# A change to a kernel

A Trainium2 kernel in raw Bass. Each change is traced through the code before it is run; then its result is given, and at the end why.

## The inputs

From the reference program:

~~~python
D_MODEL = 1024
BATCH = 1
SEQ = 128
DEPTH = 2
DEC_BATCH = 1
DEC_SEQ = 512
PAST_LEN = 128
GRID_W = 64
N_MIXERS = 2
RET_HEADS = 4
RET_DK = 256
RET_DV = 512
RET_CHUNK = 128
MLA_HEADS = 8
MLA_Q_RANK = 512
MLA_KV_RANK = 256
MLA_NOPE = 128
MLA_ROPE = 64
MLA_V = 128
ROPE_BASE = 10000.0
ATTN_BLOCK = 128
N_EXPERTS = 16
N_GROUPS = 4
EXPERTS_PER_GROUP = N_EXPERTS // N_GROUPS
TOP_K = 2
GROUP_SCORE_K = 2
EXPERT_FF = 256
EPS = 1e-6
kernel_name = "hybrid_retention_mla_moe_diffusion_step"
F32 = jnp.float32
~~~

The reference program's inputs, by name, type and shape:

~~~text
x_prompt: float32 [1, 128, 1024]
x_sample: float32 [1, 512, 1024]
state_ret_fwd: float32 [1, 1, 4, 256, 512]
state_ret_bwd: float32 [1, 1, 4, 256, 512]
cache_mla_ckv: float32 [1, 1, 128, 256]
cache_mla_kpe: float32 [1, 1, 128, 64]
c: float32 [1, 1024]
c_ctx: float32 [1024]
w_ada: float32 [2, 1024, 6144]
b_ada: float32 [2, 6144]
norm1: float32 [2, 1024]
norm2: float32 [2, 1024]
norm_final: float32 [1024]
ret_w_in: float32 [1, 1024, 8192]
ret_decay: float32 [1, 2, 4]
ret_gn: float32 [1, 2, 2048]
ret_w_out: float32 [1, 2048, 1024]
mla_w_in: float32 [1, 1024, 832]
mla_q_norm: float32 [1, 512]
mla_kv_norm: float32 [1, 256]
mla_w_uq: float32 [1, 512, 1536]
mla_w_uk: float32 [1, 256, 8, 128]
mla_w_uv: float32 [1, 256, 8, 128]
mla_w_o: float32 [1, 1024, 1024]
w_router: float32 [1024, 16]
router_bias: float32 [16]
moe_w_gate: float32 [2, 16, 1024, 256]
moe_w_up: float32 [2, 16, 1024, 256]
moe_w_down: float32 [2, 16, 256, 1024]
~~~

## The kernel

This version passes the check below. Parts that the changes do not touch are left out, as marked.

~~~python
from contextlib import ExitStack
import numpy as np
import concourse.bass as bass
from concourse import mybir
F32 = mybir.dt.float32
I32 = mybir.dt.int32
ALU = mybir.AluOpType
ACT = mybir.ActivationFunctionType
AX = mybir.AxisListType
P = 128
D = 1024
KT = D // P
TS = 512
T = 640
NT = T // P
PT = NT - 1
EPS = 1e-6
RH, DK, DV = 4, 256, 512
MH, NOPE, ROPE, QR, KVR, VD = 8, 128, 64, 512, 256, 128
NE, NG, FF = 16, 4, 256
# ... lines 21 to 35 left out
PRE_SLOTS = (2, 3, 4, 1)
PRE = len(PRE_ORDER)
USES = 10
PROD = {name: i + 1 for i, name in enumerate(("P1", "PR", "P2", "P6", "P5", "P7", "P4", "P3"))}
# ... lines 40 to 45 stand in the diff
def use_base(h):
    return h * USES + PRE
def prod_no(h, f, name):
    return h * 16 + (f * 8 + PROD[name])
# ... lines 50 to 75 left out
        self.half = reg * (per // 2) + u // 2
# ... lines 77 to 81 left out
class Chain:
    def __init__(self, eng, sem):
        self.eng, self.sem, self.c = eng, sem, Count()
    def link(self, ins):
        ins.then_inc(self.sem, 1)
        self.eng.wait_ge(self.sem, self.c.next())
def build(nc, a, out):
    ctx = ExitStack()
    with ctx:
# ... lines 91 to 93 left out
        def S(name):
            if name not in sems:
                sems[name] = ctx.enter_context(nc.semaphore(name))
            return sems[name]
# ... lines 98 to 100 left out
        ident = sb("ident", [P, P])
        ones = sb("ones", [P, P])
        before = sb("before", [P, P])
# ... lines 104 to 107 left out
        mod = sb("mod", [P, 2, 48, 2])
# ... lines 109 to 113 left out
        pick16, pick2 = pick32[:, 0:NE], pick32[:, 0:2]
        spare = sb("spare", [P, 1])
        w_rt = sb("w_rt", [P, KT * NE + NE])
# ... lines 117 to 124 left out
        half = sb("half", [P, 1])
# ... lines 126 to 131 left out
        rs = sb("rs", [P, 8])
# ... lines 133 to 153 left out
        PSUM = ctx.enter_context(nc.psum_tensor("banks", [P, 8, 512], F32))
        bank = [PSUM[:, i, :] for i in range(8)]
        def banks(b, n):
            return PSUM[:, b:b + n, :].rearrange("p b n -> p (b n)")
# ... lines 158 to 164 left out
        def carve(sizes):
            views, at = {}, 0
# ... lines 167 to 193 left out
        X = {"A11": hT[:, 0:4, 0:256], "A12": hT[:, 4:8, 0:256], "A21": hT[:, 0:4, 256:512], "A22": hT[:, 4:8, 256:512],
# ... lines 195 to 213 left out
        M = carve([("rows", 6144), ("rt", 1200), ("h2", 2048), ("xg", 2048), ("xgT", 2048),
                   ("act", 512), ("actT", 512), ("ysb", 2048), ("gate2", 1024), ("last", 1024)])
        rows = M["rows"].rearrange("p (g c d) -> p g c d", g=3, c=2)
        rt = [M["rt"][:, 80 * i:80 * i + 80].rearrange("p (t e) -> p t e", t=NT) for i in range(12)]
        last_tok = M["h2"][:, 0:T]
        s_T = M["rt"][:, 0:T]
        rq = [M["rt"][:, 960 + 20 * i:980 + 20 * i] for i in range(12)]
# ... lines 221 to 226 stand in the diff
        xg = M["xg"].rearrange("p (b d) -> p b d", b=2)
        xgT = M["xgT"].rearrange("p (b k n) -> p b k n", b=2, k=KT)
        h2T = xgT
        gact = M["act"].rearrange("p (b f) -> p b f", b=2)
        gactT = M["actT"].rearrange("p (b j n) -> p b j n", b=2, j=2)
        ysb = M["ysb"].rearrange("p (b d) -> p b d", b=2)
        gate2 = M["gate2"]
        fin_row = M["last"]
        fin = M["xgT"].rearrange("p (b d) -> p b d", b=2)
        def expert_w(b):
            w = wr[:, b * 6144:(b + 1) * 6144]
            return (w[:, 0:4096].rearrange("p (k g f) -> p k g f", k=KT, g=2),
# ... lines 239 to 296 left out
        def tile_cols(t):
            return slice(t * P, (t + 1) * P)
# ... lines 299 to 305 left out
        def overflow(eng, l):
# ... lines 307 to 312 left out
            with eng.If(r > BLK):
# ... lines 314 to 331 left out
                with eng.Fori(0, NE) as e:
                    with eng.Fori(0, nb) as b:
# ... lines 334 to 378 left out
                        if who == "dve":
                            eng.wait_ge(S(f"ov_pe{l}"), n * 4 + 1)
                            nc.vector.tensor_copy(xgT[:, 0].rearrange("p k n -> p (k n)"), banks(0, 2)).then_inc(S(f"ov_ev{l}"), 1)
# ... lines 382 to 402 left out
        def _(sp):
# ... lines 404 to 424 left out
            def head_loads(h):
# ... lines 426 to 429 left out
                for off in (0, RH * DK):
                    at = off + h * DK
                    dst = ring8(0)[:, :, 0:DK] if off == 0 else ring8(0)[:, :, DK:2 * DK]
# ... lines 433 to 437 left out
                for s, off in ((1, 2 * RH * DK), (2, 2 * RH * DK + RH * DV), (3, 2 * RH * DK + 2 * RH * DV)):
# ... lines 439 to 446 left out
                    at = off + h * DV
# ... lines 448 to 456 left out
                else:
                    at = 2 * RH * DK + h * DV
# ... lines 459 to 478 left out
            def moe_loads(l):
# ... lines 480 to 499 left out
                for t in range(NT):
# ... lines 501 to 503 left out
                    sp.wait_ge(S("h2_ready"), l * NT + t + 1)
                    sp.dma_start(h2d[l][t * P:(t + 1) * P, :], h2b[:, t % 4, :])\
                        .then_inc(S("h2_out" if t else "h2_first"), 16)
                    sp.dma_start(acc[l][t * P:(t + 1) * P, :], x[:, t, :]).then_inc(S("acc_in"), 16)
                if l == 0:
                    sp.wait_ge(S("op_done"), 10 * RH)
                else:
                    sp.wait_ge(S("mo_done"), 10)
                    w_load(1, 1)
                    sp.dma_start(fin_row, a["norm_final"].partition_broadcast(P)).then_inc(S("misc_in"), 16)
# ... lines 514 to 535 left out
            sp.wait_ge(S("op_done"), 10 * RH + NT)
# ... lines 537 to 541 left out
            def pair_w(r):
                for j in range(2):
                    at = (2 * r + j) * 192
                    sp.dma_start(wq[:, r % 2, :, j * 128:j * 128 + 128], w_uq[:, :, at:at + 128]).then_inc(S(f"wq_full{r % 2}"), 16)
# ... lines 546 to 560 left out
            sp.dma_start(out[4][0, 0], ckvn[:, PT % 2, :]).then_inc(S("cache_out"), 16)
            sp.dma_start(out[5][0, 0], kr[:, PT % 2, 0:64]).then_inc(S("cache_out"), 16)
            moe_loads(1)
            x_back(1)
            for t in range(NT):
                sp.wait_ge(S("fin_ready"), t + 1)
                dst = out[0][0] if t == PT else out[1][0, t * P:(t + 1) * P, :]
                sp.dma_start(dst, fin[:, t % 2, :]).then_inc(S(f"fin_out{t % 2}"), 16)
# ... lines 569 to 572 left out
        def _(pool):
            g = nc.gpsimd
            g.memset(ident[:], 0.0).then_inc(S("gset"), 1)
            g.memset(ones[:], 1.0).then_inc(S("gset"), 1)
            g.memset(before[:], 1.0).then_inc(S("gset"), 1)
            g.memset(half[:], -0.5).then_inc(S("gset"), 1)
# ... lines 579 to 611 left out
            ch = Chain(pool, S("pool_step"))
            def rstd(n):
                for t in range(NT):
                    pool.wait_ge(S("sq"), n * NT + t + 1)
                    if n:
                        pool.wait_ge(S("used"), n * NT - NT + t + 1)
                    ch.link(g.tensor_scalar(rs[:, t:t + 1], ss[:, t:t + 1], 1.0 / D, EPS, ALU.mult, ALU.add))
                    g.tensor_tensor(rs[:, t:t + 1], rs[:, t:t + 1], half[:], ALU.pow).then_inc(S("rstd"), 1)
            rstd(0)
            def head(h, per):
# ... lines 622 to 636 left out
                for i in range(10):
                    pool.wait_ge(S("stats"), h * 10 + i + 1)
                    ch.link(g.tensor_tensor(rv[:, i % 2:i % 2 + 1], mv[:, i % 2, 1:2], epsc[:], ALU.add))
                    g.tensor_tensor(rv[:, i % 2:i % 2 + 1], rv[:, i % 2:i % 2 + 1], half[:], ALU.pow)\
# ... lines 641 to 647 left out
            with pool.Fori(1, RH) as h:
                ch.c.enter(h, 1, 10)
                head(h, 10)
            ch.c.leave(RH)
# ... lines 652 to 657 stand in the diff
                def gather(e):
                    b = e % 2
                    if e >= 2:
                        pool.wait_ge(S("tr_done"), l * NE + e - 1)
# ... lines 662 to 686 left out
            for t in range(NT):
# ... lines 688 to 692 left out
                g.tensor_tensor(rv[:, 0:1], rv[:, 0:1], half[:], ALU.pow).then_inc(S("lat_rstd"), 1)
                g.tensor_tensor(rv[:, 1:2], rv[:, 1:2], half[:], ALU.pow).then_inc(S("lat_rstd"), 1)
# ... lines 695 to 697 left out
        def _(pe):
            mmul, tpose = nc.tensor.matmul, nc.tensor.transpose
# ... lines 700 to 703 left out
            tpose(bank[7][:, P:P + 20], vraw2[:], ident[0:20, 0:20]).then_inc(S("rows_T"), 1)
# ... lines 705 to 723 left out
            def slice_of(h, panels_before, q, s):
                if q == 0:
                    pe.wait_ge(S("ada_act"), panels_before * 2)
# ... lines 727 to 734 left out
            def panel_T(panels_before):
                pe.wait_ge(S("ada_act"), panels_before * 2 + 1)
# ... lines 737 to 739 left out
            def chunk_sum(part, j):
                pre_bank_free(j)
                pe.wait_ge(S("proj_evac"), part + 1)
                for m in range(4):
                    mm = mmul(bank[j % 4][:, 2 * m:2 * m + 2], stage[:, tile_cols(m)], pick2, start=True, stop=True)
                mm.then_inc(S("proj_done"), 1)
            def norm_T(n, src, tiles=range(NT)):
                reuse = 4 if n == 0 else 1
                for t in tiles:
                    pe.wait_ge(S("used"), n * NT + t + 1)
                    if t >= reuse:
                        pe.wait_ge(S("hTa"), n * NT + t - reuse + 1)
                        pe.wait_ge(S("hTd"), n * NT + t - reuse + 1)
                    for k in range(KT):
                        mm = tpose(banks(T_BANK[n][t], 2)[:, tile_cols(k)], src[:, t % 2, tile_cols(k)], ident[:])
# ... lines 755 to 766 stand in the diff
                pe.wait_ge(S("hTa"), n * NT + t + 1)
# ... lines 768 to 779 stand in the diff
                pe.wait_ge(S("rt_copied"), l * (NT + 1) + t + 1)
                mmul(bank[R_BANK[l]][:, t * NE:(t + 1) * NE], s_T[:, tile_cols(t)], pick16, start=True, stop=True)\
                    .then_inc(S("rt_sum"), 1)
            pe.wait_ge(S("set_a"), 19)
            pe.wait_ge(S("pick2_set"), 3)
            for j, (kind, c) in enumerate(PRE_ORDER):
                if kind == "part":
                    chunk(j, PRE_SLOTS[c])
                else:
# ... lines 789 to 792 left out
            pe.wait_ge(S("hTa"), NT)
            pe.wait_ge(S("hTd"), NT)
            def out_proj(h, slot):
                def y_T(t):
# ... lines 797 to 802 left out
                    else:
                        pe.wait_ge(S("yt_evac"), h * NT - NT + t - 1)
# ... lines 805 to 808 left out
                for t in range(NT):
                    if t + 1 < NT:
                        y_T(t + 1)
                    pe.wait_ge(S("yt_evac"), h * NT - NT + t + 1)
# ... lines 813 to 815 left out
                    for hf in range(2):
                        if t:
                            pe.wait_ge(S("op_evac"), h * 10 - 10 + 2 * t + hf - 1)
# ... lines 819 to 823 left out
                    if isinstance(h, int):
                        if t == 1:
                            pe.wait_ge(S("proj_evac"), use_base(RH))
                            pe.wait_ge(S("misc_in"), 48)
# ... lines 828 to 831 left out
            def products(h, f, slot):
                first = isinstance(h, int)
                B = w_blocks(f, slot)
                def product(name, start):
                    dst = bank[BANK_OF[name]]
# ... lines 837 to 851 left out
                elif not first:
                    pe.wait_ge(S("ada_act"), h * 2 + 2)
# ... lines 854 to 877 left out
            def head(h):
# ... lines 879 to 892 left out
                if not first:
                    pe.wait_ge(S("yt_evac"), h * NT)
                for t in range(NT):
                    dst = bank[4][:, tile_cols(t)] if t < 4 else bank[5][:, 0:P]
# ... lines 897 to 910 left out
                if not first:
                    pe.wait_ge(S("op_evac"), h * 10)
# ... lines 913 to 949 left out
            def rows_T(l):
                pe.wait_ge(S("modB"), l + 1)
                tpose(bank[4][0:96, 0:P], mod[:, l].rearrange("p m c -> p (m c)"), ident[:]).then_inc(S("rows_T"), 1)
            head(0)
            pe.wait_ge(S("kd_ready"), NSS)
            rows_T(0)
            per = (5, 3, 1, 1, 0)
            with pe.Fori(1, RH) as h:
                for f, n in zip(full, per):
                    f.enter(h, 1, n)
                head(h)
# ... lines 961 to 973 stand in the diff
                mmul(bank[5][:, 0:NT * NE], before[:], flat, start=True, stop=False)
                for j in range(NT - 1):
# ... lines 976 to 981 stand in the diff
                    mm = mmul(bank[6][32 * g:32 * g + 32, P:2 * P], sent[:, q].rearrange("p o e -> p (o e)"), onehot[:, q, :],
                              start=(q < 4), stop=(q + 4 >= 2 * NT), tile_position=(0, 32 * g))
                mm.then_inc(S("rt_sum"), 1)
                pe.wait_ge(S("rt_copied"), (l + 1) * (NT + 1))
                mmul(bank[6][:, 0:32], sums_T, pick32[:], start=True, stop=True).then_inc(S("ids_mm"), 1)
                def gathered_T(e):
                    pe.wait_ge(S(f"gath{e.par}"), l * 128 + e.half * 16 + 16)
                    pe.wait_ge(S("xa"), l * NE + e.n)
                    pe.wait_ge(S("xd"), l * NE + e.n)
                    for k in range(KT):
                        mm = tpose(banks(0, 2)[:, tile_cols(k)], xg[:, e.par, tile_cols(k)], ident[:])
# ... lines 993 to 1002 left out
                def act_T(e):
                    pe.wait_ge(S("act"), l * NE + e.n + 1)
                    pe.wait_ge(S("actT"), l * NE + e.n)
                    for j in range(2):
                        mm = tpose(bank[3][:, tile_cols(j)], gact[:, e.par, tile_cols(j)], ident[:])
                    mm.then_inc(S("at_done"), 1)
                def down(e):
                    pe.wait_ge(S("actT"), l * NE + e.n + 1)
                    if not (isinstance(e.n, int) and e.n < 2):
                        pe.wait_ge(S("yd"), l * NE + e.n - 1)
                    for hf in range(2):
                        for j in range(2):
# ... lines 1015 to 1020 stand in the diff
                overflow(pe, l)
                pe.wait_ge(S("yd"), l * NE + NE)
                pe.wait_ge(S("pick2_set"), l + 4)
                for t in range(NT):
                    if t >= 3:
                        pe.wait_ge(S("x_add"), 10 * RH + l * NT + t - 2)
                    b0 = (4, 6, 2, 4, 6)[t]
                    for hf in range(2):
                        mm = mmul(bank[b0 + hf][:], last_tok[:, tile_cols(t)], ysb[:, 1, hf * 512:hf * 512 + 512],
# ... lines 1030 to 1047 left out
            def lat_T(t):
# ... lines 1049 to 1062 left out
                tpose(bank[b0 + 1][:, tile_cols(2)], kp, ident[:]).then_inc(S("lat_tr"), 1)
            def latent(t):
                pe.wait_ge(S("hTa"), 2 * NT + t + 1)
                pe.wait_ge(S("hTd"), 2 * NT + t + 1)
                if t == 0:
                    pe.wait_ge(S("mw_in"), 32)
                    pe.wait_ge(S("x_add"), 10 * RH + NT)
# ... lines 1070 to 1187 left out
            for t in range(NT):
# ... lines 1189 to 1192 left out
                for hf in range(2):
                    if t:
                        pe.wait_ge(S("mo_evac"), 2 * t + hf - 1)
# ... lines 1196 to 1205 left out
        def _(act):
            A_ = nc.scalar.activation
            ch = Chain(act, S("act_step"))
# ... lines 1209 to 1212 left out
            A_(cdec[:], lg[:], ACT.Exp, scale=float(P)).then_inc(S("set_a"), 1)
# ... lines 1214 to 1218 left out
            for c in range(8):
                A_(mask[:, c, :], dist[:, c // 4, :], ACT.Exp, scale=lg[:, c:c + 1]).then_inc(S("set_a"), 1)
            for c in range(8):
                A_(qdec[:, c, :], dist[:, 2 + c // 4, :], ACT.Exp, scale=lg[:, c:c + 1]).then_inc(S("set_a"), 1)
            act.wait_ge(S("rows_T"), 1)
            A_(cond[:, 0:16].rearrange("p (k c) -> p c k", c=2), bank[7][:, 112:128].rearrange("p (c k) -> p c k", c=2), ACT.Silu)\
                .then_inc(S("set_a"), 1)
            A_(vt1[:], bank[7][:, 0:P], ACT.Copy).then_inc(S("set_a"), 1)
            A_(vt2[:], bank[7][:, P:P + 20], ACT.Copy).then_inc(S("set_a"), 1)
            def square(n, t):
                if n == 0:
                    act.wait_ge(S(f"x_back{t}"), 16)
                elif n == 1:
                    act.wait_ge(S("x_add"), 10 * RH - 10 + 2 * t + 2)
                elif n == 3:
                    act.wait_ge(S("mx_add"), 2 * t + 2)
                else:
                    act.wait_ge(S("x_add"), 10 * RH + (n // 2 - 1) * NT + t + 1)
                if t:
                    act.wait_ge(S("sq"), n * NT + t)
                A_(junk[n], x[:, t, :], ACT.Square, accum_out=ss[:, t:t + 1]).then_inc(S("sq"), 1)
            def chunk_stage(n):
                act.wait_ge(S("proj_done"), n + 1)
                A_(stage[:], bank[n % 4], ACT.Copy).then_inc(S("proj_evac"), 1)
# ... lines 1243 to 1251 left out
            def panel_stage(slices):
                act.wait_ge(S("ada_done"), slices)
                A_(stage[:], bank[3], ACT.Copy).then_inc(S("ada_act"), 1)
            def panel_evac(l, panel, panels_before):
                act.wait_ge(S("ada_T"), panels_before + 1)
                dst = mod[:, l, 16 * panel:16 * panel + 16, :] if isinstance(panel, int) else mod[:, l, bass.ds(panel * 16, 16), :]
                src = bank[3].rearrange("p (m g r) -> p g m r", m=4, g=4)[:, :, :, 0:2]
                A_(dst.rearrange("p (g m) c -> p g m c", g=4), src, ACT.Copy).then_inc(S("ada_act"), 1)
            def norm_evac(n, l, t):
                c = 1 if t == PT else 0
                act.wait_ge(S("tr"), n * NT + t + 1)
# ... lines 1263 to 1265 left out
                for k in range(4):
                    ins = A_(hT[:, k, tile_cols(t)], src[:, tile_cols(k)], ACT.Identity,
                             scale=a1[:, l, k, c:c + 1], bias=mod[:, l, k, c:c + 1])
                ins.then_inc(S("hTa"), 1)
            def h2_evac(l, t):
# ... lines 1271 to 1277 stand in the diff
            for i in range(NT + 2):
                if i < NT:
                    square(0, i)
                if i >= 2:
                    norm_evac(0, 0, i - 2)
            def y_evac(h, t):
# ... lines 1284 to 1286 left out
                A_(yT[:, t % 2].rearrange("p j n -> p (j n)"), bank[4 + t % 2], ACT.Copy).then_inc(S("yt_evac"), 1)
            def product_copies(h, f):
# ... lines 1289 to 1291 left out
                A_(p1, bank[BANK_OF["P1"]], ACT.Copy).then_inc(S("st_a"), 1)
                act.wait_ge(S("st_mm"), prod_no(h, f, "PR"))
                if f == 0:
                    dst, src = qk4[:, :, :, TS:T], bank[3].rearrange("p (c j n) -> p c j n", c=2, j=2)
                else:
                    dst, src = vv[:, PT, :], bank[3]
                A_(dst, src, ACT.Copy).then_inc(S("st_a"), 1)
                act.wait_ge(S("st_mm"), prod_no(h, f, "P2"))
                A_(result(f, 0, 0), pair(bank[BANK_OF["P2"]]), ACT.Copy).then_inc(S("st_a"), 1)
# ... lines 1301 to 1335 left out
            def rows_evac(l):
                act.wait_ge(S("rows_T"), l + 2)
                if l:
                    act.wait_ge(S("rows_out0"), 16)
                A_(mod_rows[:], bank[4][0:96, 0:P], ACT.Copy).then_inc(S("set_a"), 1)
            head(0)
            rows_evac(0)
            with act.Fori(1, RH) as h:
                head(h)
            act.wait_ge(S("S_saved"), 32 * RH)
# ... lines 1346 to 1366 stand in the diff
                    act.wait_ge(S("tr_done"), l * NE + e.n + 1)
                    if not (isinstance(e.n, int) and e.n < 2):
                        act.wait_ge(S("gu_done"), l * NE + e.n - 1)
                    A_(xgT[:, e.par, 0:4, :].rearrange("p k n -> p (k n)"), bank[0], ACT.Copy).then_inc(S("xa"), 1)
# ... lines 1371 to 1373 left out
                def actT_evac(e):
                    act.wait_ge(S("at_done"), l * NE + e.n + 1)
                    A_(gactT[:, e.par].rearrange("p j n -> p (j n)"), bank[3][:, 0:FF], ACT.Copy).then_inc(S("actT"), 1)
# ... lines 1377 to 1391 left out
            def normalise(t):
                act.wait_ge(S("rstd"), 2 * NT + t + 1)
                if t >= 2:
                    act.wait_ge(S("tr"), 2 * NT + t - 1)
                A_(xn[1][:, t % 2, :], x[:, t, :], ACT.Copy, scale=rs[:, t:t + 1]).then_inc(S("used"), 1)
# ... lines 1397 to 1424 left out
            for kt in range(6):
                act.wait_ge(S("v_done"), 2 * kt + 1)
                A_(V[:, kt, 0:512], bank[4 + (2 * kt) % 4], ACT.Copy).then_inc(S("va"), 1)
            SCALE = (NOPE + ROPE) ** -0.5
            def head_evac(h):
                act.wait_ge(S("hp_done"), h.n * 4 + 1)
                A_(qnT[:, h.par, 0:TS], bank[1], ACT.Copy).then_inc(S("hp_a"), 1)
                act.wait_ge(S("hp_done"), h.n * 4 + 3)
                A_(knT[:, h.par, 0:512], bank[3], ACT.Copy).then_inc(S("hp_a"), 1)
# ... lines 1434 to 1441 left out
            def probT_evac(h, t):
# ... lines 1443 to 1447 left out
                A_(prT[:, gp].rearrange("p k n -> p (k n)")[:, 0:w], banks(4, 2)[:, 0:w], ACT.Copy).then_inc(S("pt_a"), 1)
# ... lines 1449 to 1465 left out
            def oT_evac(t):
                act.wait_ge(S("o_tr"), t + 1)
                if t >= 2:
                    act.wait_ge(S("mo_done"), 2 * t - 2)
                A_(oTb[:, t % 2, 0:4, :].rearrange("p k n -> p (k n)"), bank[2], ACT.Copy).then_inc(S("oTa"), 1)
# ... lines 1471 to 1479 stand in the diff
                    oT_evac(t + 2)
            moe(1)
            for t in range(NT):
                square(4, t)
        @block.vector
        def _(dve):
            v = nc.vector
            ch = Chain(dve, S("dve_step"))
            def cols2(ap, n):
                return ap.unsqueeze(2).to_broadcast([P, n, 2])
            def mod_first(l, hi):
                m = mod[:, l, 0:hi, :]
# ... lines 1492 to 1495 left out
            def mod_rest(l, lo):
# ... lines 1497 to 1500 left out
                v.scalar_tensor_tensor(out=m, in0=m, scalar=1.0, in1=cols2(vt2[:, 8 * l:8 * l + 8], 8),
                                       op0=ALU.add, op1=ALU.mult).then_inc(S("modB"), 1)
            def h_evac(n, l, t):
                c = 1 if t == PT else 0
                dve.wait_ge(S("tr"), n * NT + t + 1)
                dve.wait_ge(S("modA"), l + 1)
                src = bank[T_BANK[n][t] + 1]
                for k in range(4):
                    ins = v.tensor_scalar(hT[:, 4 + k, tile_cols(t)], src[:, tile_cols(k)], a1[:, l, 4 + k, c:c + 1],
                                          mod[:, l, 4 + k, c:c + 1], ALU.mult, ALU.add)
                ins.then_inc(S("hTd"), 1)
            def normalise(t):
                dve.wait_ge(S("rstd"), t + 1)
                if t >= 2:
# ... lines 1515 to 1527 stand in the diff
                dve.wait_ge(S("used"), n * NT + t + 1)
                v.tensor_tensor(hb, hb, rows[:, 1, c, :], ALU.add).then_inc(S("h2_ready"), 1)
            def h2_evac(l, t):
# ... lines 1531 to 1537 stand in the diff
            v.tensor_reduce(pick32[:], ident[:].rearrange("p (g c) -> p c g", g=4), AX.X, ALU.add)\
                .then_inc(S("pick2_set"), 1)
            dve.wait_ge(S("set_a"), 21)
            dve.wait_ge(S("proj_evac"), PRE)
            mod_first(0, 16)
# ... lines 1543 to 1548 left out
            def op_evac(h):
                for t in range(NT):
                    c = 1 if t == PT else 0
                    for hf in range(2):
                        n = h * 10 + (2 * t + hf - 10)
                        dve.wait_ge(S("op_done"), n + 1)
                        if t or hf:
                            dve.wait_ge(S("x_add"), n)
                        v.tensor_tensor(t1, bank[6 + hf], g1[0][:, c, hf * 512:hf * 512 + 512], ALU.mult).then_inc(S("op_evac"), 1)
                        dve.wait_ge(S("op_evac"), n + 1)
                        xs = x[:, t, hf * 512:hf * 512 + 512]
                        v.tensor_tensor(xs, xs, t1, ALU.add).then_inc(S("x_add"), 1)
# ... lines 1561 to 1567 stand in the diff
                    if name == "S1":
                        dve.wait_ge(S("hTa"), NT - 1)
                        dve.wait_ge(S("hTd"), NT - 1)
                    elif name == "S2":
                        dve.wait_ge(S("st_d"), 1)
                    elif name == "S4":
                        dve.wait_ge(S("st_d"), 2)
                    v.tensor_tensor(X[name], X[p_], X[q_], op).then_inc(S("st_d"), 1)
# ... lines 1576 to 1603 left out
            def head(h):
# ... lines 1605 to 1609 left out
                if not first:
                    op_evac(h)
                    dve.wait_ge(S("x_add"), h * 10)
                product_sums(h, 1, 1 if first else 0)
                dve.wait_ge(S("att_done"), h * 2 + 1)
                for r in range(2):
                    m = mask[:, r * 4 + h:r * 4 + h + 1, :] if first else mask[:, bass.ds(h + r * 4, 1), :]
                    v.tensor_tensor(attm[:, r, 0:4, :], bank[4].rearrange("p (t n) -> p t n", t=4),
                                    m.to_broadcast([P, 4, P]), ALU.mult).then_inc(S("attm"), 1)
# ... lines 1619 to 1632 left out
                for i, (t, r) in enumerate(STEPS):
                    if i in STATE_STEPS:
# ... lines 1635 to 1639 left out
                        else:
                            ins = v.scalar_tensor_tensor(out=s, in0=s, scalar=col(cdec, r), in1=banks(6, 2),
# ... lines 1642 to 1665 left out
            ch.link(v.tensor_scalar(R["mask"], R["mask"], DK ** -0.5, None, ALU.mult))
            ch.link(v.tensor_scalar(kdec[:], kdec[:], DK ** -0.5, None, ALU.mult))
            head(0)
            dve.wait_ge(S("ada_act"), 4)
            mod_rest(0, 16)
            dve.wait_ge(S("g1_in0"), 32)
            with dve.Fori(1, RH) as h:
                ch.c.enter(h, 1, 25)
                head(h)
            ch.c.leave(RH)
# ... lines 1676 to 1685 stand in the diff
                bc5 = lambda ap: ap.unsqueeze(1).to_broadcast([P, NT, NE])
                bce = lambda ap: ap.unsqueeze(2).to_broadcast([P, NT, NE])
                L = ch.link
                L(v.tensor_tensor(sbias, s, bc5(bias_row[:]), ALU.add))
# ... lines 1690 to 1696 left out
                b4 = lambda ap: ap.unsqueeze(2).to_broadcast([P, NT, NG])
# ... lines 1698 to 1732 left out
                v.tensor_tensor(onehot, row_no[:].unsqueeze(1).to_broadcast([P, 2 * NT, P]),
                                rank.unsqueeze(2).to_broadcast([P, 2 * NT, P]), ALU.is_equal).then_inc(S("onehot"), 1)
# ... lines 1735 to 1775 left out
                def y_evac(e):
                    dve.wait_ge(S("down_done"), l * NE + e.n + 1)
                    dve.wait_ge(S("gate2_set"), l * NE + e.n + 1)
                    if not (isinstance(e.n, int) and e.n < 2):
                        dve.wait_ge(S(f"y_out{e.par}"), l * (112 if e.par else 128) + e.half * 16)
                    v.tensor_tensor(ysb[:, e.par, :], banks(4 + 2 * e.par, 2), gate2, ALU.mult).then_inc(S("yd"), 1)
# ... lines 1782 to 1792 left out
                dve.wait_ge(S("h2_first"), 16 * l + 16)
# ... lines 1794 to 1804 left out
                for t in range(NT):
                    dve.wait_ge(S(f"x_back{t}"), 32 + 16 * l)
                    dve.wait_ge(S("op_done"), 10 * RH + l * NT + t + 1)
                    v.tensor_tensor(x[:, t, :], x[:, t, :], banks((4, 6, 2, 4, 6)[t], 2), ALU.add).then_inc(S("x_add"), 1)
# ... lines 1809 to 1814 left out
            def final(t):
                if t == 0:
                    dve.wait_ge(S("misc_in"), 64)
                dve.wait_ge(S("rstd"), 4 * NT + t + 1)
# ... lines 1819 to 1823 left out
            def latent(t):
# ... lines 1825 to 1834 left out
                for o in range(2):
                    ins = v.tensor_tensor(m[:, :, o, :], kp[:, :, 1 - o, :], sn[:, :, o, :], ALU.mult)
# ... lines 1837 to 1839 left out
                for o in range(2):
                    ins = v.tensor_tensor(swap(kr[:, t % 2, 64:128])[:, :, 1 - o, :], swap(kro[:, 0:64])[:, :, o, :],
# ... lines 1842 to 1850 left out
            for t in range(NT):
                if t == 0:
                    dve.wait_ge(S("tab_in"), 96)
                    dve.wait_ge(S("misc_in"), 48)
# ... lines 1855 to 1865 left out
            def head_evac(h):
                p = h % 2
                def rotate(dst, src, cols):
                    for j in range(2):
                        rows_of = slice(64 * j, 64 * j + 64)
                        for g in range(2):
                            ins = v.tensor_tensor(dst[64 * g:64 * g + 64, j], src[rows_of], CS[rows_of, g, cols], ALU.mult)
# ... lines 1873 to 1894 left out
            def o_evac(h, t):
                dve.wait_ge(S("pv_done"), h.n * 5 + t + 1)
                dst = o_all[:, t, h.n * VD:h.n * VD + VD] if isinstance(h.n, int) else o_all[:, t, bass.ds(h.n * VD, VD)]
                v.tensor_scalar(dst, bank[6][:, 0:VD], sm_inv[:, t:t + 1], None, ALU.mult).then_inc(S("o_ev"), 1)
# ... lines 1899 to 1915 left out
            for h in range(MH):
                head_evac(h)
                if h:
                    tail(fixed(h - 1, 2))
# ... lines 1920 to 1925 stand in the diff
                    dve.wait_ge(S("mo_done"), 2 * t - 2)
                v.tensor_copy(oTb[:, t % 2, 4:8, :].rearrange("p k n -> p (k n)"), bank[3]).then_inc(S("oTd"), 1)
            oT_evac(0)
            for t in range(NT):
                c = 1 if t == PT else 0
                if t + 1 < NT:
                    oT_evac(t + 1)
                for hf in range(2):
                    n = 2 * t + hf
                    dve.wait_ge(S("mo_done"), n + 1)
                    dve.wait_ge(S("mx_add"), n)
                    v.tensor_tensor(mtmp, bank[4 + hf], g1[1][:, c, hf * 512:hf * 512 + 512], ALU.mult)\
                        .then_inc(S("mo_evac"), 1)
                    dve.wait_ge(S("mo_evac"), n + 1)
                    xs = x[:, t, hf * 512:hf * 512 + 512]
# ... lines 1941 to 1947 stand in the diff
        "w_ada", "b_ada", "norm1", "norm2", "norm_final", "ret_w_in", "ret_decay", "ret_gn", "ret_w_out",
        "mla_w_in", "mla_q_norm", "mla_kv_norm", "mla_w_uq", "mla_w_uk", "mla_w_uv", "mla_w_o",
        "w_router", "router_bias", "moe_w_gate", "moe_w_up", "moe_w_down"]
_OUTS = [(1, P, D), (1, TS, D), (1, 1, RH, DK, DV), (1, 1, RH, DK, DV), (1, 1, P, KVR), (1, 1, P, ROPE)]
# ... lines 1952 to 1985 left out
~~~

## The check

Each version is built for the chip and then run in the instruction-level simulator with its race detector on. The run must end, and the outputs must be finite and agree with the reference within bounds. A version can fail by a data race, a semaphore race, a deadlock, NaN or inf, wrong values, a read of memory that it has not written, or a refusal by the build. The simulator fills memory that was never written with NaN and refuses most reads of bytes that still belong to an earlier tile.

## Change 1, to the kernel above

~~~diff
--- before.py
+++ after.py
@@ -40,6 +40,7 @@
 BANK_OF = {"P1": 1, "P2": 1, "P6": 2, "P7": 2, "P5": 0, "P3": 0, "P4": 3, "PR": 3}
 ADDS = {name: i + 1 for i, name in enumerate(("T1", "T2", "T3", "T4", "u2", "u3", "C22", "C21", "C12"))}
 COPIES = {"p1": 1, "PR": 2, "C11": 3}
+RAW_BANK = (4, 2)
 T_BANK = {0: (4, 6, 0, 2, 4), 2: (0, 0, 0, 0, 0)}
 R_BANK = (2, 6)
 ST_BANK = (3, 7)
@@ -221,6 +222,9 @@
         h2b = arena[:, 6144 + 1200:6144 + 1200 + 4 * D].rearrange("p (b d) -> p b d", b=4)
         onehot = M["xgT"][:, 0:10 * P].rearrange("p (q n) -> p q n", n=P)
         sums_T = M["xgT"][:, 10 * P:11 * P]
+        w_mod = M["rt"][:, 640:912]
+        w_shift = M["rt"][:, 912:944]
+        w_tmp = M["rt"][:, 944:1072]
         pairs = M["rt"][:, 640:760].rearrange("p (q e) -> p q e", e=6)
         sent = M["rt"][:, 640:960].rearrange("p (q o e) -> p q o e", o=2, e=NE)
         gate_dense = M["rt"][:, 480:560].rearrange("p (t e) -> p t e", t=NT)
@@ -652,6 +656,10 @@
             def moe(l):
                 n = 2 * l + 1
                 rstd(n)
+                pool.wait_ge(S("used"), (n + 1) * NT)
+                pool.wait_ge(S("rows_in"), 96 * l + 96)
+                ch.link(g.tensor_tensor(h2b[:, 0, :], h2b[:, 0, :], rows[:, 0, 1, :], ALU.mult))
+                g.tensor_tensor(h2b[:, 0, :], h2b[:, 0, :], rows[:, 1, 1, :], ALU.add).then_inc(S("h2_ready"), 1)
                 pool.wait_ge(S("h2_first"), 16 * l + 16)
                 pool.wait_ge(S("h2_out"), (16 * NT - 16) * (l + 1))
                 pool.wait_ge(S("ids_ready"), l + 1)
@@ -755,12 +763,16 @@
                     mm.then_inc(S("tr"), 1)
             def h2_T(l, t):
                 n = 2 * l + 1
-                pe.wait_ge(S("h2_ready"), l * NT + t + 1)
-                if t:
+                if l == 0:
+                    pe.wait_ge(S("x_add"), 10 * RH - 10 + 2 * t + 2)
+                else:
+                    pe.wait_ge(S("mx_add"), 2 * t + 2)
+                last = t == NT - 1
+                if t and not last:
                     pe.wait_ge(S("hTa"), n * NT + t)
                     pe.wait_ge(S("hTd"), n * NT + t)
                 for k in range(KT):
-                    mm = tpose(banks(0, 2)[:, tile_cols(k)], h2b[:, t % 4, tile_cols(k)], ident[:])
+                    mm = tpose(banks(RAW_BANK[l] if last else 0, 2)[:, tile_cols(k)], x[:, t, tile_cols(k)], ident[:])
                 mm.then_inc(S("tr"), 1)
             def router(l, t):
                 n = 2 * l + 1
@@ -768,12 +780,16 @@
                 pe.wait_ge(S("hTd"), n * NT + t + 1)
                 if t:
                     router_sum(l, t - 1)
-                elif l == 0:
-                    pe.wait_ge(S("ada_act"), 10)
+                else:
+                    if l == 0:
+                        pe.wait_ge(S("ada_act"), 10)
+                    pe.wait_ge(S("rt_w"), l + 1)
+                    mmul(bank[R_BANK[l]][:, P:P + 2 * NE], ones[:], w_shift, start=True, stop=True)
+                at = P if t == PT else 0
                 for i in range(2):
                     for g in range(4):
                         k = 2 * g + i
-                        mm = mmul(bank[ST_BANK[l]][32 * g:32 * g + 32, 0:P], w_rt[:, NE * k:NE * k + 32], h2T[:, t % 2, k, :],
+                        mm = mmul(bank[ST_BANK[l]][32 * g:32 * g + 32, 0:P], w_mod[:, at + NE * k:at + NE * k + 32], h2T[:, t % 2, k, :],
                                   start=(i == 0), stop=(i == 1), tile_position=(0, 32 * g))
                 mm.then_inc(S("router_mm"), 1)
             def router_sum(l, t):
@@ -961,13 +977,21 @@
             for f in full:
                 f.leave(RH)
             out_proj(RH, 4)
-            pe.wait_ge(S("yt_evac"), NT * RH)
-            rows_T(1)
+            def idle_products(b, n):
+                for _ in range(n):
+                    mmul(bank[b][:, 0:P], ident[:], ident[:], start=True, stop=True)
+            IDLE_BANK = (7, 4)
             def moe(l):
+                h2_T(l, NT - 1)
                 router(l, NT - 2)
-                h2_T(l, NT - 1)
                 router(l, NT - 1)
                 router_sum(l, NT - 1)
+                if l == 0:
+                    rows_T(1)
+                    pe.wait_ge(S("op_evac"), 10 * RH)
+                else:
+                    pe.wait_ge(S("mo_evac"), 10)
+                idle_products(IDLE_BANK[l], 20)
                 pe.wait_ge(S("sel"), l + 1)
                 msk = rt[3]
                 flat = msk.rearrange("p t e -> p (t e)")
@@ -976,6 +1000,7 @@
                     mmul(bank[5][:, (j + 1) * NE:NT * NE], ones[:],
                          msk[:, j:j + 1, :].to_broadcast([P, NT - 1 - j, NE]), start=False, stop=(j == NT - 2))
                 mmul(bank[5][:, NT * NE:2 * NT * NE], ones[:], flat, start=True, stop=True).then_inc(S("rank_done"), 1)
+                idle_products(IDLE_BANK[l], 8)
                 pe.wait_ge(S("onehot"), l + 1)
                 for q in range(2 * NT):
                     g = q % 4
@@ -1015,6 +1040,7 @@
                             mm = mmul(bank[4 + 2 * e.par + hf][:], gactT[:, e.par, j, :],
                                       expert_w(e.buf)[1][:, j, hf * 512:hf * 512 + 512], start=(j == 0), stop=(j == 1))
                     mm.then_inc(S("down_done"), 1)
+                idle_products(IDLE_BANK[l], 30)
                 gathered_T(fixed(0, 4))
                 pe_step(pe, gate_up, gathered_T, down, act_T)
                 down(fixed(NE - 1, 4))
@@ -1271,7 +1297,8 @@
                 act.wait_ge(S("tr"), (2 * l + 1) * NT + t + 1)
                 if t >= 2:
                     act.wait_ge(S("router_mm"), l * NT + t - 1)
-                A_(h2T[:, t % 2, 0:4, :].rearrange("p k n -> p (k n)"), bank[0], ACT.Copy).then_inc(S("hTa"), 1)
+                A_(h2T[:, t % 2, 0:4, :].rearrange("p k n -> p (k n)"), bank[RAW_BANK[l] if t == NT - 1 else 0], ACT.Copy)\
+                    .then_inc(S("hTa"), 1)
             def router_copy(l, t):
                 act.wait_ge(S("router_mm"), l * NT + t + 1)
                 A_(s_T[:, tile_cols(t)], bank[ST_BANK[l]][:, 0:P], ACT.Copy).then_inc(S("rt_copied"), 1)
@@ -1346,21 +1373,26 @@
             y_evac(RH, 0)
             y_evac(RH, 1)
             for t in range(NT):
-                square(1, t)
                 if t:
                     h2_evac(0, t - 1)
+                square(1, t)
+                if t == 2:
+                    A_(spare[:], half[:], ACT.Sigmoid)
                 if t >= 2:
                     router_copy(0, t - 2)
                 if t + 2 < NT:
                     y_evac(RH, t + 2)
-            rows_evac(1)
             def moe(l):
+                h2_evac(l, NT - 1)
                 router_copy(l, NT - 2)
-                A_(spare[:], half[:], ACT.Sigmoid)
-                h2_evac(l, NT - 1)
                 router_copy(l, NT - 1)
-                act.wait_ge(S("rt_sum"), l * (NT + 1) + NT)
-                A_(rt[0].rearrange("p t e -> p (t e)"), bank[R_BANK[l]][:, 0:NT * NE], ACT.Sigmoid).then_inc(S("sig_s"), 1)
+                act.wait_ge(S("logits"), (l + 1) * NT)
+                A_(rt[0].rearrange("p t e -> p (t e)"), rt[1].rearrange("p t e -> p (t e)"), ACT.Sigmoid).then_inc(S("sig_s"), 1)
+                act.wait_ge(S("rstd"), (2 * l + 2) * NT)
+                act.wait_ge(S("h2_first"), 16 * l + 16)
+                A_(h2b[:, 0, :], x[:, PT, :], ACT.Copy, scale=rs[:, PT:PT + 1]).then_inc(S("used"), 1)
+                if l == 0:
+                    rows_evac(1)
                 act.wait_ge(S("rt_sum"), (l + 1) * (NT + 1))
                 A_(sums_T, bank[6][:, P:2 * P], ACT.Copy).then_inc(S("rt_copied"), 1)
                 def x_evac(e):
@@ -1471,9 +1503,11 @@
             oT_evac(0)
             oT_evac(1)
             for t in range(NT):
-                square(3, t)
                 if t:
                     h2_evac(1, t - 1)
+                square(3, t)
+                if t == 2:
+                    A_(spare[:], half[:], ACT.Sigmoid)
                 if t >= 2:
                     router_copy(1, t - 2)
                 if t + 2 < NT:
@@ -1515,13 +1549,10 @@
                     dve.wait_ge(S("tr"), t - 1)
                 v.tensor_scalar(xn[0][:, t % 2, :], x[:, t, :], rs[:, t:t + 1], None, ALU.mult).then_inc(S("used"), 1)
             def h2_rows(l, t):
-                n, c = 2 * l + 1, 1 if t == PT else 0
+                n, c = 2 * l + 1, 0
                 if t == 0:
                     dve.wait_ge(S("rows_in"), 96 * l + 96)
                 dve.wait_ge(S("rstd"), n * NT + t + 1)
-                if t >= 4:
-                    dve.wait_ge(S("tr"), n * NT + t - 3)
-                    dve.wait_ge(S("h2_first"), 16 * l + 16)
                 hb = h2b[:, t % 4, :]
                 v.scalar_tensor_tensor(out=hb, in0=x[:, t, :], scalar=rs[:, t:t + 1], in1=rows[:, 0, c, :],
                                        op0=ALU.mult, op1=ALU.mult).then_inc(S("used"), 1)
@@ -1531,7 +1562,26 @@
                 dve.wait_ge(S("tr"), (2 * l + 1) * NT + t + 1)
                 if t >= 2:
                     dve.wait_ge(S("router_mm"), l * NT + t - 1)
-                v.tensor_copy(h2T[:, t % 2, 4:8, :].rearrange("p k n -> p (k n)"), bank[1]).then_inc(S("hTd"), 1)
+                v.tensor_copy(h2T[:, t % 2, 4:8, :].rearrange("p k n -> p (k n)"), bank[RAW_BANK[l] + 1 if t == NT - 1 else 1])\
+                    .then_inc(S("hTd"), 1)
+            def router_weights(l):
+                dve.wait_ge(S("modB"), l + 1)
+                dve.wait_ge(S("misc_in"), 48)
+                e8 = lambda ap: ap.rearrange("p (k e) -> p k e", k=KT)
+                wide = lambda j, c: mod[:, l, 8 * j:8 * j + 8, c].unsqueeze(2).to_broadcast([P, KT, NE])
+                for c in range(2):
+                    ch.link(v.tensor_tensor(e8(w_mod[:, c * P:c * P + P]), e8(w_rt[:, 0:P]), wide(4, c), ALU.mult))
+                    ch.link(v.tensor_tensor(e8(w_tmp), e8(w_rt[:, 0:P]), wide(3, c), ALU.mult))
+                    ch.link(v.tensor_reduce(w_shift[:, c * NE:c * NE + NE], w_tmp.rearrange("p (k e) -> p e k", k=KT), AX.X, ALU.add))
+                v.memset(w_mod[:, 2 * P:2 * P + NE], 0.0).then_inc(S("rt_w"), 1)
+            def logits(l, t):
+                dve.wait_ge(S("rt_sum"), l * (NT + 1) + t + 1)
+                dve.wait_ge(S("rstd"), (2 * l + 1) * NT + t + 1)
+                c = NE if t == PT else 0
+                if t == 0:
+                    ch.link(v.tensor_copy(w_tmp[:, 0:2 * NE], bank[R_BANK[l]][:, P:P + 2 * NE]))
+                v.scalar_tensor_tensor(out=rt[1][:, t, :], in0=bank[R_BANK[l]][:, t * NE:t * NE + NE], scalar=rs[:, t:t + 1],
+                                       in1=w_tmp[:, c:c + NE], op0=ALU.mult, op1=ALU.add).then_inc(S("logits"), 1)
             dve.wait_ge(S("gset"), 20)
             v.memset(cond[:, 16:46], 0.0).then_inc(S("pick2_set"), 1)
             v.memset(w_rt[:, KT * NE:KT * NE + NE], 0.0).then_inc(S("pick2_set"), 1)
@@ -1561,7 +1611,8 @@
                     if isinstance(h, int):
                         if t:
                             h2_evac(0, t - 1)
-                        h2_rows(0, t)
+                        if t < NT - 1:
+                            h2_rows(0, t)
             def x_sums():
                 for name, (p_, q_, op) in (("S1", ("A21", "A22", ALU.add)), ("S2", ("S1", "A11", ALU.subtract)),
                                            ("S3", ("A11", "A21", ALU.subtract)), ("S4", ("A12", "S2", ALU.subtract))):
@@ -1676,10 +1727,12 @@
             dve.wait_ge(S("ada_act"), 10)
             mod_first(1, 48)
             mod_rest(1, 48)
+            router_weights(0)
             op_evac(RH)
             def moe(l):
                 h2_evac(l, NT - 1)
-                dve.wait_ge(S("misc_in"), 48)
+                for t in range(NT):
+                    logits(l, t)
                 dve.wait_ge(S("sig_s"), l + 1)
                 s, sbias, msk, chosen, oh1, oh2, tmp, tmp2 = rt[:8]
                 grp = lambda ap: ap.rearrange("p t (g e) -> p (t g) e", g=NG)
@@ -1920,6 +1973,7 @@
                 main(fixed(h, 2))
             tail(fixed(MH - 1, 2))
             dve.wait_ge(S("g1_in1"), 32)
+            router_weights(1)
             def oT_evac(t):
                 dve.wait_ge(S("o_tr"), t + 1)
                 if t >= 2:
@@ -1941,7 +1995,8 @@
                     v.tensor_tensor(xs, xs, mtmp, ALU.add).then_inc(S("mx_add"), 1)
                 if t:
                     h2_evac(1, t - 1)
-                h2_rows(1, t)
+                if t < NT - 1:
+                    h2_rows(1, t)
             moe(1)
             final(NT - 1)
 _INS = ["x_prompt", "x_sample", "state_ret_fwd", "state_ret_bwd", "cache_mla_ckv", "cache_mla_kpe", "c", "c_ctx",
~~~

### Trace

**Step 1. The hunks in order.**
- `RAW_BANK = (4, 2)`: PSUM pair for the last tile's raw transpose.
- `w_mod` = rt 640:912, `w_shift` = 912:944, `w_tmp` = 944:1072, inside the 1200 columns of `M["rt"]`.
- Pool `moe`: builds tile 4 of h2 in `h2b[:, 0]`; touches `used`, `rows_in`, `h2_ready`.
- `h2_T`: transposes raw `x`, waits on `x_add` / `mx_add`; last tile goes to `RAW_BANK`.
- `router`: weights from `w_mod`, one added product into `bank[R_BANK[l]][:, P:P + 2 * NE]`, waits on `rt_w`.
- PE `moe`: reordered; `rows_T(1)` moved; `idle_products` in bank 7 or 4.
- ACT: h2 copies, square order, Sigmoid from `rt[1]`, scaled copy of `x[:, PT]`, `rows_evac(1)` moved.
- DVE: `h2_rows` only for t < 4; new `router_weights`, `logits`; `misc_in` wait moved.

**Step 2. Algebra of the router.** Does scaling after the sum give the same logits? h2 = rs·x·scale + shift, so logits = rs·Σ x·(scale·w) + Σ shift·w. `wide(4, c)` reads chunks 32..39, and `wide(3, c)` reads 24..31. With six groups of eight chunks these are scale2 and shift2. `mod_rest` applies (1 + m)·vt2 to a slice whose bounds are left out. `ones` times `w_shift` sums over partitions into every row. `w_tmp[:, c:c + NE]` with c = 0 or 16 selects the condition. The formula is consistent.

**Step 3. Overrun of the 32-column slices.** k = 7, at = 0 reads 112:144, which enters the c = 1 half and is finite. k = 7, at = 128 reads 240:272, whose last 16 columns come from `v.memset(w_mod[:, 2 * P:2 * P + NE], 0.0)`. Rows 16..31 of each quadrant are garbage, but `pick16` has ones only at p % 32 < 16. That is harmless. The `rt_w` increment follows links on every earlier write, so PE reads finished data.

**Step 4. Overlaps inside `M["rt"]`.** `rt[1]` is 80:160, inside `s_T` 0:640. Logits t = 0, 1, 2 write 80:128, in `s_T` tile 0, read by the first sum. t = 3 and 4 write 128:160, tile 1; `rt_sum` has then reached 4 and 5. `sent` covers `w_mod`, but it is written after `sel`, hence after the last sum. `w_tmp` meets `rq[0]` to `rq[5]`, used later on DVE. Whether the retention or MLA carve still uses 640:1072 when `router_weights` runs is in left-out lines.

**Step 5. Counts.** `used` for l = 0: five from norm 0, four from `h2_rows`, one from ACT, giving 10 = (n + 1)·NT. For l = 1 it is 15 + 4 + 1 = 20. `h2_ready`: DVE gives four, Pool the fifth. The Pool increment follows ACT's `used`, which follows `logits`, which follows DVE's fourth, so SP's wait for 4 has one meaning. `rstd` waits of 10 and 20 match. `rs` is rewritten by `rstd(2)` only after `sq` 11, which comes after the MoE.

**Step 6. h2b slot 0.** ACT waits `h2_first` 16l + 16 before rewriting it, so tile 0 has left. Pool multiplies after `used`, links, adds, then increments `h2_ready`. `last_tok` shares these bytes; its writer shows an `h2_first` wait, and lines after it are left out. The old slot use was also t % 4 = 0, so the address set is the same.

**Step 7. Progress.** ACT t = 1 waits `tr` 6, which needs x_add of tile 0 only. DVE does op t = 1, then `h2_evac(0, 0)`, then `h2_rows(0, 1)`, which needs square(1, 1), placed after ACT's evac. No cycle appears. For t = 4, `h2_evac` needs `router_mm` 3, from router(l, 2), whose call site is in left-out lines 828-831. `rows_evac(1)` now follows `h2_first`; if SP waited on it before the h2 stores there would be a cycle, but those lines are left out.

**Step 8. Banks of the raw transpose and the fillers.** l = 0, tile 4 uses banks 4 and 5, last holding y transposes; PE waited for every `yt_evac` in `out_proj(RH)`. `rows_T(1)` rewrites bank 4 after router(l, 4) waited `hTa` and `hTd`. Filler bank 7 follows `op_evac` 10·RH, and filler bank 4 follows `mo_evac` 10. For l = 1, banks 2 and 3 last held `oT`; the waits for that are in left-out lines.

**Step 9. Who reads the sum bank, and when?** Formerly ACT read it once, after `act.wait_ge(S("rt_sum"), l * (NT + 1) + NT)`, with all five sums done. Now DVE runs, directly after `h2_evac(l, 4)`:
`dve.wait_ge(S("rt_sum"), l * (NT + 1) + t + 1)`, then for t = 0 `v.tensor_copy(w_tmp[:, 0:2 * NE], bank[R_BANK[l]][:, P:P + 2 * NE])`.
For l = 0 this needs `rt_sum` 1, long reached, and reads bank 2 on 128 partitions. PE meanwhile is in router(0, 4): it waits `hTd` 10, raised by that same `h2_evac`, then calls router_sum(0, 3), writing `bank[2][:, 48:64]`. After it comes router_sum(0, 4), writing 64:80. Does anything order logits(0, 0) with these? router_sum waits `rt_copied`, an ACT semaphore; PE never waits on `logits` before them. Nothing does.
Middle trip: logits(0, 2) needs `rt_sum` 3, while sums 4 and 5 may be running. Last trip: `rt_sum` 5, safe. For l = 1 it is the same with bank 6.

**Step 10. Does disjointness of columns help?** The PSUM page of the Trainium skill says a TensorE write and a VectorE read of one bank and quadrant at once raise a collision even at disjoint columns, and that guarding must be by bank and quadrant. Both accesses cover all four quadrants. Both sides are released by the same DVE completion, so the overlap is near in time.

**Step 11. Other new operands.** Pool touches only SBUF. `scalar_tensor_tensor` in `logits` has a single PSUM tensor, the others in SBUF. ACT's copy scale is a [P, 1] column. All are legal.

**Step 12. Weighing.** The arithmetic, counts and byte overlaps hold on the printed lines. What stands out is the per-tile `rt_sum` wait in `logits`, which leaves DVE's reads of bank 2 (or 6) unordered with PE's later sums into that bank. The arena place of `router_weights` and SP's order stay unseen. The forecast is a PSUM bank conflict between `logits` and `router_sum`; the remaining doubt is whether the detector flags accesses at disjoint columns.

Verdict before the run: it fails with a data race (chance of passing: 42 in 100).

### Result

The version failed with a data race.

~~~text
PsumBankConflict: PSUM bank conflict (core 0): PE WRITE(banks) and the earlier DVE READ(banks) both use PSUM bank 2, partitions 0-31, and nothing orders them: the earlier instruction is DVE instruction #514 and engine PE is only synchronized with DVE instructions through #512.
Prior Instruction I-7197 : DVE TensorCopy wait:S[rstd]>=6 out=[dt.float32@arena_set+7088:[[19712, 128], [1, 32]]] in=[dt.float32@banks_set+1152:[[4096, 128], [1, 32]]]  update:S[dve_step]++1
Current Instruction I-2893 :  PE Matmult wait:S[rt_copied]>=3 out=[dt.float32@banks_set+1056:[[4096, 128], [1, 16]]] in=[dt.float32@pick32_set:[[32, 128], [1, 16]], dt.float32@arena_set+6400:[[19712, 128], [1, 128]]] start_tensor_calc=True stop_tensor_calc=True tile_size=(128, 128) tile_position=(0, 0)  update:S[rt_sum]++1
~~~

## Trying a fix

Step 9 found this. Offset 1152 is bank 2, column P: the TensorCopy in logits(0, 0), whose own wait is rstd 6. Offset 1056 is column 32: router_sum(0, 2), waiting rt_copied 3, one sum before those step 9 lists. Every read must follow all five sums.

~~~diff
--- before.py
+++ after.py
@@ -1576,5 +1576,5 @@
                 v.memset(w_mod[:, 2 * P:2 * P + NE], 0.0).then_inc(S("rt_w"), 1)
             def logits(l, t):
-                dve.wait_ge(S("rt_sum"), l * (NT + 1) + t + 1)
+                dve.wait_ge(S("rt_sum"), l * (NT + 1) + NT)
                 dve.wait_ge(S("rstd"), (2 * l + 1) * NT + t + 1)
                 c = NE if t == PT else 0
~~~

The fifth sum follows the other four and the shift product on PE, so its count orders all reads of bank 2 or 6 after them. PE and ACT reach that sum without logits, and h2_evac(l, 4) comes first on DVE, so no cycle arises. The sixth rt_sum increment comes after onehot, so the count stays clear. The hidden risks are SP's unseen order around rows_evac(1) and the unseen writer of last_tok. Chance of passing: 80 in 100.

The patched version passed the check.

The run confirms that waiting for all five sums closes the conflict; the patched version was not run on a chip. It cures the fault: no sum into the bank is pending when `logits` first reads it. It gives up the overlap of tiles 0 to 3 of `logits` with later sums. "Every read must follow all five sums" is stricter than the rule. A read may also come before a sum, if PE waits for that read before it issues the sum. The patch uses only the first order. No run tested the other hunks alone.

## Why change 1 failed

The rule is on the PSUM page of the Trainium skill: a TensorE write and a VectorE read of one bank and quadrant at once collide even at disjoint columns, and the colliding reads mostly return wrong data. A chip would be harmed when the two overlap.

Before the change, ACT alone read the finished sums, once, after its `rt_sum` wait for all five.

Sum 2 is exposed through the new PE order. `moe` issues `h2_T(l, NT - 1)` before `router(l, NT - 2)`, so DVE's `h2_evac(l, NT - 1)` can finish, and `logits` begin, while PE is still ahead of that sum.

The trace in hindsight. The forecast was right. Step 9 decided it: `logits` waits per tile on `rt_sum` while PE still sums into the same bank, and "Nothing does" order them.

The pair was too narrow. Step 9 puts PE in `router(0, 4)`, with sums 3 and 4 exposed to the copy, while the reported write is sum 2, in `router(0, 3)`.

Step 10 is false for the reported pair: "Both sides are released by the same DVE completion". `router_sum(0, 2)` needs `hTd` 9 and `rt_copied` 3, not `hTd` 10.

The result settles step 12's doubt: disjoint columns are flagged. Steps 4, 6, 7 and 8 left points to left-out lines; the patched version keeps those parts, and its run raised no fault in them.

To carry over. When a single read of a PSUM bank after all its matmuls is split into per-tile reads, check each of the reads against every matmul into the same bank and quadrant that can still be pending, disjoint columns included. Each such pair needs an order, one way or the other. Recheck from the new PE issue order which matmuls can still be pending.
